# A change to a kernel

A Trainium2 kernel in Tile. Each change is traced through the code before it is run; then its result is given, and at the end why.

## The inputs

From the reference program:

~~~python
D_MODEL = 1024
BATCH = 1
SEQ = 4096
DEPTH = 1
HEAD_DIM = 64
ATTN_WIDTH = D_MODEL // 2
N_ATTN_HEADS = ATTN_WIDTH // HEAD_DIM
SG_WIDTH = D_MODEL // 2
SG_GROUP_DIM = 64
N_SG_GROUPS = SG_WIDTH // SG_GROUP_DIM
SG_CHUNK = 128
MEM_WIDTH = D_MODEL // 2
N_MEM_HEADS = 4
MEM_HEAD_DIM = MEM_WIDTH // N_MEM_HEADS
N_MEM = 256
D_MIX = ATTN_WIDTH + SG_WIDTH + MEM_WIDTH
IN_WIDTHS = (ATTN_WIDTH, ATTN_WIDTH, ATTN_WIDTH, ATTN_WIDTH,
             2 * SG_WIDTH, SG_WIDTH,
             MEM_WIDTH, MEM_WIDTH)
IN_WIDTH = sum(IN_WIDTHS)
DILATED_CONFIGS = ((128, 1), (512, 4), (2048, 16))
BAND_BLOCK = 64
N_REL_BUCKETS = 32
REL_MAX_DISTANCE = 1024
EPS = 1e-6
NEG_BIG = -1e30
kernel_name = "hybrid_dilated_sgu_memory_layer"
_first_inputs = setup_inputs
_narrow_inputs = setup_inputs
~~~

The reference program's inputs, by name, type and shape:

~~~text
x: float32 [1, 4096, 1024]
mem: float32 [1, 256, 1024]
norm_g: float32 [1, 1024]
mem_norm_g: float32 [1, 1024]
w_in: float32 [1, 1024, 4608]
sg_ln_g: float32 [1, 512]
sg_ln_b: float32 [1, 512]
sg_w: float32 [1, 8, 128, 128]
sg_b: float32 [1, 8, 128]
w_mem_kv: float32 [1, 1024, 1024]
w_out: float32 [1, 1536, 1024]
rel_bias: float32 [32, 8]
final_norm_g: float32 [1024]
~~~

## The kernel

This version passes the check below. Parts that the changes do not touch are left out, as marked.

~~~python
import math
from contextlib import ExitStack
import numpy as np
import concourse.bass as bass
import concourse.tile as tile
from concourse import mybir
from concourse.masks import make_identity
F32 = mybir.dt.float32
F32R = mybir.dt.float32r
AF = mybir.ActivationFunctionType
ALU = mybir.AluOpType
AX = mybir.AxisListType
PSUM = bass.MemoryType.PSUM
DRAM = bass.MemoryType.DRAM
S = 4096
D = 1024
KT = 8
P = 128
TT = 512
NT = S // TT
NR = 16
NI = 256
HI = 128
NH = 8
HD = 64
CFG = (1, 4, 16)
EPS = 1e-6
NEG = -1e30
RL = 384
def f(ap):
    return ap.bitcast(F32)
def sig(t, r4):
    return t.rearrange("p (u a b i) -> p a u i b", a=4, b=4, i=4)[:, r4]
def nat(t, r4):
    return t.rearrange("p (u i b a) -> p a u i b", a=4, b=4, i=4)[:, r4]
class Builder:
    def __init__(self, ctx, tc, a):
        self.ctx, self.tc, self.nc, self.a = ctx, tc, tc.nc, a
        nc = self.nc
        self.const = ctx.enter_context(tc.tile_pool(name="const", bufs=1))
        self.dram = ctx.enter_context(tc.tile_pool(name="dram", bufs=1, space=DRAM))
        c = self.const
        self.ident = c.tile([P, P], F32, name="ident")
        make_identity(nc, self.ident)
        self.mhalf = c.tile([P, 8], F32, name="mhalf")
        nc.gpsimd.memset(self.mhalf, -1.0)
        nc.scalar.activation(self.mhalf, self.mhalf, AF.Copy, scale=0.5)
        self.g_in = c.tile([P, KT], F32, name="g_in")
        nc.sync.dma_start(self.g_in, a["norm_gT"])
        self.g_q = c.tile([P, KT], F32, name="g_q")
        nc.vector.tensor_scalar_mul(self.g_q, self.g_in, HD ** -0.5)
        self.g_mem = c.tile([P, KT], F32, name="g_mem")
        nc.sync.dma_start(self.g_mem, a["mem_norm_gT"])
        self.rs_x = c.tile([P, S // P], F32, name="rs_x")
        self.rs_m = c.tile([P, 2], F32, name="rs_m")
        def dt(name, shape):
            t = self.dram.tile(shape, F32, name=name)
            setattr(self, name, t)
        dt("qH", [512, S])
        dt("qL", [512, S])
        dt("kH", [512, S])
        dt("kL", [512, S])
        dt("v1", [S, NH * 2 * HD])
        dt("v4", [S, NH * 2 * HD])
        dt("vF", [S, NH * HD])
        dt("rD", [1, S])
        dt("rM", [1, 256])
        dt("ysg", [S, 512])
        dt("ymT", [512, S])
        dt("GT", [512, S])
        dt("oH", [512, S])
        dt("oL", [512, S])
        dt("lD", [NH, S])
        dt("iD", [NH, S])
        dt("rowD", [3, NH, RL])
        dt("tabD", [NH, P, 3 * 256])
    def after(self, inst, prev):
        if prev is not None:
            self.tc.add_manual_dep(inst.ins, prev.ins.name, mybir.DependencyInfo(mybir.DependencyClass.NoSync, mybir.DependencyReason.DATA),
                                   reason="order")
    def rsqrt(self, out, ss, n, pool):
        nc = self.nc
        w = ss.shape[1]
        t = pool.tile([P, 8], F32, name="rsq_t", tag="rsq_t", bufs=2)
        nc.vector.tensor_scalar(t[:, :w], ss, 1.0 / n, EPS, ALU.mult, ALU.add)
        nc.gpsimd.tensor_tensor(out, t[:, :w], self.mhalf[:, :w], ALU.pow)
    def bias_tables(self, p, pp):
        nc, a = self.nc, self.a
        rb = p.tile([33, NH], F32, name="rb", bufs=1)
        nc.sync.dma_start(rb[:32], a["rel_bias"])
        nc.gpsimd.memset(rb[32:33], NEG)
        for c in range(3):
            oh = p.tile([33, RL], F32, name="oh", bufs=2)
            nc.sync.dma_start(oh, a["onehot"][:, c, :])
            yield
            ps = pp.tile([P, 512], F32, name="btps", tag="misc", bufs=1)
            nc.tensor.matmul(ps[:NH, :RL], rb, oh, start=True, stop=True)
            rows = p.tile([NH, RL], F32, name="rows", bufs=2)
# ... lines 99 to 101 left out
        for i in range(3 * NH + 2):
            yield
            if i < 3 * NH:
                c, h = divmod(i, NH)
                raws[i] = p.tile([P, 256], F32, name="btraw", bufs=3)
                src = self.rowD[c, h]
                nc.sync.dma_start(raws[i], bass.AP(src.tensor, src.offset, [[1, P], [1, 256]]))
            if i >= 2:
                c, h = divmod(i - 2, NH)
                nr = NR // CFG[c]
                tab = p.tile([P, 256], F32, name="bttab", bufs=2)
# ... lines 113 to 123 left out
    def load_w_kt(self, i, src, g, kt):
        nc = self.nc
        pool = self.px if i == 0 else self.pw
        raw = self.px.tile([P, 512], F32, name="raw", tag="raw", bufs=5)
        nc.sync.dma_start(raw, src[kt * P:(kt + 1) * P, :])
        h = pool.tile([P, 512], F32R, name="wh", tag="wh%d" % i, bufs=8)
        lo = pool.tile([P, 512], F32R, name="wl", tag="wl%d" % i, bufs=8)
        nc.scalar.activation(h, raw, AF.Copy, scale=g[:, kt:kt + 1])
        nc.vector.scalar_tensor_tensor(lo, raw, g[:, kt:kt + 1], f(h), ALU.mult, ALU.subtract)
        return h, lo
    def load_w(self, i, src, g):
        hl = [self.load_w_kt(i, src, g, kt) for kt in range(KT)]
        return [x[0] for x in hl], [x[1] for x in hl]
    def w_in(self, c):
        return self.a["w_in"][:, c:c + 512]
    def load_x_kt(self, src, kt, n=TT):
        nc = self.nc
        raw = self.px.tile([P, 512], F32, name="raw", tag="raw", bufs=5)
        nc.sync.dma_start(raw[:, :n], src[kt * P:(kt + 1) * P, :])
        h = self.px.tile([P, TT], F32R, name="xh", tag="xh", bufs=10)
        lo = self.px.tile([P, TT], F32R, name="xl", tag="xl", bufs=10)
        nc.scalar.copy(h[:, :n], raw[:, :n])
        nc.vector.tensor_sub(lo[:, :n], raw[:, :n], f(h[:, :n]))
        return h, lo
    def load_x(self, src, n=TT):
        hl = [self.load_x_kt(src, kt, n) for kt in range(KT)]
        return [x[0] for x in hl], [x[1] for x in hl]
    def mm3(self, out, pairs):
        nc = self.nc
        n = len(pairs)
        for i, ((lh, ll), (rh, rl)) in enumerate(pairs):
            nc.tensor.matmul(out, lh, rh, start=i == 0, stop=False)
            nc.tensor.matmul(out, lh, rl, start=False, stop=False)
            nc.tensor.matmul(out, ll, rh, start=False, stop=i == n - 1)
    def proj_T(self, ps, W, X, cb, n=TT):
        c = slice(cb * P, (cb + 1) * P)
        self.mm3(ps[:, :n], [((W[0][k][:, c], W[1][k][:, c]), (X[0][k][:, :n], X[1][k][:, :n])) for k in range(KT)])
    def proj_N(self, ps, W, X, st):
        c = slice(st * P, (st + 1) * P)
        self.mm3(ps, [((X[0][k][:, c], X[1][k][:, c]), (W[0][k], W[1][k])) for k in range(KT)])
    def split(self, pool, src, shape, tag, bufs, scale=None):
        nc = self.nc
        h = pool.tile(shape, F32R, name=tag + "h", tag=tag + "h", bufs=bufs)
        lo = pool.tile(shape, F32R, name=tag + "l", tag=tag + "l", bufs=bufs)
        nc.scalar.copy(h, src)
        nc.vector.tensor_sub(lo, src, f(h))
        return h, lo
    def proj_T_outer(self, pss, W, X, cbs, mid=None):
        for k in range(KT):
            for ps, cb in zip(pss, cbs):
                c = slice(cb * P, (cb + 1) * P)
                for i, (l, r) in enumerate(((W[0][k][:, c], X[0][k]), (W[0][k][:, c], X[1][k]), (W[1][k][:, c], X[0][k]))):
                    self.nc.tensor.matmul(ps, l, r, start=k == 0 and i == 0, stop=k == KT - 1 and i == 2,
                                          skip_group_check=True)
    def pass_a(self):
        nc, tc, a = self.nc, self.tc, self.a
        with tc.tile_pool(name="pa", bufs=2, reuse_waits="tile") as p, \
                tc.tile_pool(name="ppa", bufs=2, space=PSUM, reuse_waits="tile") as pp:
            def acc():
                return pp.tile([P, 512], F32, name="acc", tag="acc", bufs=7)
            def values(T, X, rs):
                for j in range(4):
                    ps = acc()
                    self.proj_N(ps, self.Wv, X, j)
                    t = p.tile([P, TT], F32, name="t")
                    nc.vector.tensor_scalar_mul(t, ps, rs[:, j:j + 1])
                    vt = p.tile([P, NH, 2, HD], F32R, name="vt")
                    tv = t.rearrange("p (h e) -> p h e", e=HD)
                    nc.scalar.copy(vt[:, :, 0, :], tv)
                    nc.vector.tensor_sub(vt[:, :, 1, :], tv, f(vt[:, :, 0, :]))
                    tok = slice(T * TT + j * P, T * TT + (j + 1) * P)
                    vv = f(vt).rearrange("p h s e -> p (h s e)")
                    nc.sync.dma_start(self.v1[tok, :], vv)
                    for u in range(2):
                        U = 8 * T + 2 * j + u
# ... lines 199 to 201 left out
                        nc.sync.dma_start(bass.AP(self.vF.tensor, self.vF.offset + U * 4 * 512,
                                                  [[NI * 512, 16], [512, 4], [1, 512]]), t[hp])
            def mem_rstd():
                ss = p.tile([P, 4], F32, name="ss")
                for j in range(2):
                    self.sumsq(p, ss, j, a["mem"][j * P:(j + 1) * P, :])
                self.rsqrt(self.rs_m, ss[:, :2], D, p)
            bt = self.bias_tables(p, pp)
            for T in range(NT):
# ... lines 211 to 215 left out
                else:
                    X = self.load_x(xs)
                ss = p.tile([P, 4], F32, name="ss")
# ... lines 219 to 227 left out
                rsb = self.bcast(p, pp.tile([P, 512], F32, name="pr", tag="misc", bufs=1), rs, 4)
# ... lines 229 to 232 left out
                rsn = p.tile([1, TT], F32, name="rsn")
# ... lines 234 to 239 left out
                for W, done, dh, dl in ((Wq, pq, self.qH, self.qL), (Wk, pk, self.kH, self.kL)):
                    for cb in range(4):
# ... lines 242 to 246 left out
                        t = p.tile([P, TT], F32, name="t")
# ... lines 248 to 262 left out
    def sumsq(self, p, ss, j, src):
        xn = p.tile([P, D], F32, name="xn")
        self.nc.sync.dma_start(xn, src)
        self.nc.scalar.activation(xn, xn, AF.Square, accum_out=ss[:, j:j + 1])
    def bcast(self, p, pr, rs, n):
        for j in range(n):
            self.nc.tensor.matmul(pr[:, j * P:(j + 1) * P], rs[:, j:j + 1].broadcast_to([P, P]), self.ident,
                                  start=True, stop=True)
        rsb = p.tile([P, TT], F32, name="rsb", bufs=2)
        self.nc.scalar.copy(rsb[:, :n * P], pr[:, :n * P])
        return rsb
    def pass_b(self):
        nc, tc, a = self.nc, self.tc, self.a
        w_in = a["w_in"]
        with tc.tile_pool(name="pb", bufs=1, reuse_waits="tile") as p, tc.tile_pool(name="ppb", bufs=2, space=PSUM, reuse_waits="tile") as pp:
            rsn = p.tile([P, S // P], F32, name="rsn")
            nc.sync.dma_start(rsn, self.rD.rearrange("a (c p) -> p (a c)", p=P), allow_slow_non_contiguous=True)
            raw = p.tile([P, 8, P], F32, name="sgraw", tag="u")
            nc.sync.dma_start(raw, a["sg_wT"])
            sw = self.split(p, raw, [P, 8, P], "sgw", 1)
            sgb = p.tile([P, 8], F32, name="sgb")
            nc.sync.dma_start(sgb, a["sg_bT"])
            lng = p.tile([P, 512], F32, name="lng")
            nc.sync.dma_start(lng, a["sg_ln_g"].broadcast_to([P, 512]))
            lnb = p.tile([P, 512], F32, name="lnb")
            nc.sync.dma_start(lnb, a["sg_ln_b"].broadcast_to([P, 512]))
            W = {0: self.Wvv}
            for T in range(NT):
                X = self.load_x(a["xT"][:, T * TT:(T + 1) * TT])
                vvh = p.tile([P, 4, 512], F32R, name="vvh")
                vvl = p.tile([P, 4, 512], F32R, name="vvl")
                u = p.tile([P, 4, 512], F32, name="u", tag="u")
                for j in range(4):
                    rs = rsn[:, 4 * T + j:4 * T + j + 1]
                    ps = pp.tile([P, 512], F32, name="acc", tag="acc", bufs=4)
                    self.proj_N(ps, W[0], X, j)
                    t = p.tile([P, 512], F32, name="t", tag="t1", bufs=3)
                    nc.scalar.activation(t, ps, AF.Gelu_apprx_tanh, scale=rs)
                    st = p.tile([P, 6], F32, name="st", bufs=2)
                    nc.vector.bn_stats(st, t)
                    mv = p.tile([P, 2], F32, name="mv", bufs=2)
                    nc.vector.bn_aggr(mv, st)
                    rv = p.tile([P, 1], F32, name="rv", bufs=2)
# ... lines 306 to 315 left out
                for j in range(4):
                    rs = rsn[:, 4 * T + j:4 * T + j + 1]
                    ps = pp.tile([P, 512], F32, name="acc", tag="acc", bufs=4)
                    self.proj_N(ps, W[1], X, j)
                    nc.scalar.activation(u[:, j, :], ps, AF.Gelu_apprx_tanh, scale=rs)
                for j in range(4):
                    rs = rsn[:, 4 * T + j:4 * T + j + 1]
                    ps = pp.tile([P, 512], F32, name="acc", tag="acc", bufs=4)
                    self.proj_N(ps, W[2], X, j)
                    t = p.tile([P, 512], F32, name="t", tag="t1", bufs=3)
                    nc.scalar.activation(t, ps, AF.Silu, scale=rs)
                    nc.vector.tensor_mul(u[:, j, :], u[:, j, :], t)
                for g in range(8):
                    if g % 2 == 0:
                        pm = pp.tile([P, 2, 256], F32, name="pm", bufs=2)
# ... lines 331 to 335 left out
    def pass_c(self, env):
        nc, tc, a = self.nc, self.tc, self.a
        sc = 128 ** -0.5
        with tc.tile_pool(name="pc", bufs=1, reuse_waits="tile") as p, \
                tc.tile_pool(name="ppc", bufs=2, space=PSUM, reuse_waits="tile") as pp:
            kmh = p.tile([P, 4, 256], F32R, name="kmh")
            kml = p.tile([P, 4, 256], F32R, name="kml")
            vmh = p.tile([P, 2, 512], F32R, name="vmh")
            vml = p.tile([P, 2, 512], F32R, name="vml")
            def block(W, X, cb, rsb):
                ps = pp.tile([P, 512], F32, name="acc", tag="acc", bufs=3)
                self.proj_T(ps, W, X, cb)
                t = p.tile([P, TT], F32, name="t", bufs=2)
                nc.vector.tensor_mul(t, ps, rsb)
                return t
            def scores(m, q):
                prs = []
                for s2 in range(2):
                    ps = pp.tile([P, 2, 256], F32, name="s", tag="s", bufs=2)
# ... lines 355 to 357 left out
                    mx = p.tile([P, 2], F32, name="mx", bufs=2)
                    nc.vector.tensor_reduce(mx, ps, AX.X, ALU.max)
                    nc.vector.tensor_scalar_mul(mx, mx, -sc)
                    pr = p.tile([P, 2, 256], F32, name="pr", bufs=3)
                    l = p.tile([P, 2], F32, name="l", bufs=2)
# ... lines 363 to 366 left out
                    for e in range(2):
                        nc.vector.tensor_scalar_mul(pr[:, e, :], pr[:, e, :], l[:, e:e + 1])
                    prs.append(pr)
                return prs
            def transposes(prs):
                pts = []
                for mt in range(2):
                    pt = pp.tile([P, 512], F32, name="pt", tag="pt", bufs=2)
                    for s in range(4):
                        nc.tensor.transpose(pt[:, s * P:(s + 1) * P], prs[s // 2][:, s % 2, mt * P:(mt + 1) * P], self.ident)
                    pts.append(self.split(p, pt, [P, 512], "pt", 2))
                return pts
            def values(m, pts, sil, ts_):
                rows = slice(m * P, (m + 1) * P)
                om = pp.tile([P, 512], F32, name="om", bufs=1)
                self.mm3(om, [((vmh[:, mt, rows], vml[:, mt, rows]), pts[mt]) for mt in range(2)])
                y = p.tile([P, TT], F32, name="y", bufs=2)
                nc.vector.tensor_mul(y, om, sil)
                nc.sync.dma_start(self.ymT[rows, ts_], y)
            def acc(m=0):
                return pp.tile([P, 512], F32, name="acc", tag="acc", bufs=3)
            X = self.load_x(a["memT"], 256)
# ... lines 389 to 398 left out
            W = self.load_w(0, a["w_kv"][:, 512:1024], self.g_mem)
            rsb = self.bcast(p, acc(), rs, 2)
            for m in range(4):
                t = p.tile([P, TT], F32, name="t", bufs=2)
# ... lines 403 to 405 left out
            for j in range(2):
                ps = acc()
                self.proj_N(ps, W, X, j)
                t = p.tile([P, TT], F32, name="t", bufs=2)
# ... lines 410 to 414 left out
            for T in range(NT):
                ts_ = slice(T * TT, (T + 1) * TT)
                X = self.load_x(a["xT"][:, ts_])
                rsb = p.tile([P, TT], F32, name="rsb", bufs=2)
                nc.sync.dma_start(rsb, self.rD[:, ts_].broadcast_to([P, TT]))
                for m in range(4):
# ... lines 421 to 425 left out
                    sil = p.tile([P, TT], F32, name="sil", bufs=3)
# ... lines 427 to 438 left out
    def pass_g(self, env):
        nc, a = self.nc, self.a
        X = self.load_x(a["xT"][:, :TT])
        for T in range(NT):
            ts_ = slice(T * TT, (T + 1) * TT)
            p, hl = None, []
            for m in range(4):
                if p is not env["p"]:
                    p = env["p"]
                    rsb = p.tile([P, TT], F32, name="rsb", bufs=2)
# ... lines 449 to 466 left out
                if T < NT - 1 and m >= 2:
                    for kt in ((0, 1), range(2, KT))[m - 2]:
                        hl.append(self.load_x_kt(a["xT"][:, (T + 1) * TT:(T + 2) * TT], kt))
                t = p.tile([P, TT], F32, name="t", bufs=env["t"])
                nc.vector.tensor_mul(t, ps, rsb)
# ... lines 472 to 474 left out
            X = [x[0] for x in hl], [x[1] for x in hl]
    def attention(self, gates, env, right):
        nc, tc, a = self.nc, self.tc, self.a
        LAG = 5
        units = [(h, half) for h in range(NH) for half in range(2)]
        with tc.tile_pool(name="te", bufs=1, reuse_waits="tile") as te, \
                tc.tile_pool(name="atp", bufs=2, space=PSUM, reuse_waits="tile") as pp, \
                tc.tile_pool(name="atd", bufs=2, space=DRAM) as pd, ExitStack() as late, ExitStack() as mid:
# ... lines 483 to 485 left out
            def groups(half):
                out = []
                for c, d in enumerate(CFG):
                    nr = NR // d
                    w = P // nr
                    for g in range(4):
                        blks = []
                        for jj in range(4):
# ... lines 494 to 497 left out
                            else:
                                cls, J = 4 * g + jj, half
                            nu = 2 * NI // w
                            u0, u1 = max(0, 2 * J - 1), min(nu, 2 * J + 3)
                            r0 = cls if c < 2 else g + 4 * jj
                            blks.append(dict(cls=cls, J=J, u0=u0, u1=u1, o=u0 - (2 * J - 1), n=64 * (u1 - u0),
                                             nA=64 * (2 * J + 1 - u0), nB=64 * (u1 - 2 * J - 1), r0=r0))
                        out.append(dict(c=c, d=d, nr=nr, w=w, g=g, blks=blks, cols=[(4 * g + jj, 16 + 4 * jj + g, 32 + 4 * jj + g)[c] for jj in range(4)]))
                return [out[4 * c + g] for g in range(4) for c in (0, 2, 1)]
            def alloc_unit(u):
                h, half = units[u]
                e = {}
                if half == 0:
                    p = (te, tl)[h % 2]
                    e["k"] = p.tile([P, S], F32R, name="k")
                    e["tab"] = p.tile([P, 3, 256], F32, name="tab")
                else:
                    e["k"], e["tab"] = st[u - 1]["k"], st[u - 1]["tab"]
                p = (te, tl)[u % 2]
                e["qhh"] = p.tile([P, S // 2], F32R, name="qhh")
                e["ql"] = p.tile([P, S // 2], F32R, name="ql")[:HD]
                e["mcol"] = te.tile([P, 48], F32, name="mcol", bufs=2)
# ... lines 520 to 522 left out
            def alloc_out(u):
                e = st[u]
                e["lcol"] = tl.tile([P, 48], F32, name="lcol", bufs=2)
                if u:
                    e["oacc"] = tl.tile([P, S // 2], F32, name="oacc", bufs=2)
                nc.gpsimd.memset(e["oacc"], 0.0)
            def load_unit(u):
                h, half = units[u]
                e = st[u]
                hs = slice(h * HD, (h + 1) * HD)
                qs = slice(half * 2048, (half + 1) * 2048)
                L = [(e["qhh"][:HD], self.qH[hs, qs]), (e["qhh"][HD:], self.qH[hs, qs]), (e["ql"], self.qL[hs, qs])]
                if half == 0:
                    for c in range(2):
                        cs = slice(c * 2048, (c + 1) * 2048)
                        L += [(e["k"][:HD, cs], self.kH[hs, cs]), (e["k"][HD:, cs], self.kL[hs, cs])]
                    L.append((e["tab"], self.tabD[h].rearrange("p (c k) -> p c k", c=3)))
                return [lambda o=o, i=i: nc.sync.dma_start(f(o) if o.dtype == F32R else o, i) for o, i in L]
            def stage1(u, gi, b2):
                e = st[u]
                half = units[u][1]
                G = e["groups"][gi]
                c, d, nr, w = G["c"], G["d"], G["nr"], G["w"]
                if b2 == 0:
                    n_ = max(B["n"] for B in G["blks"])
                    nb = (13 + LAG) // 3
                    e["ring"][gi] = te.tile([P, 4, n_], F32, name="ring", tag="ring%d" % n_, bufs=nb if n_ < 256 else 13 + LAG - nb)
                ring = e["ring"][gi]
                ps = pp.tile([P, 2, 256], F32, name="s", tag="s", bufs=3)
                for b1 in range(2):
                    B = G["blks"][2 * b2 + b1]
# ... lines 554 to 565 left out
                for b1 in range(2):
                    bi = 2 * b2 + b1
                    B = G["blks"][bi]
# ... lines 569 to 577 left out
            def dram4(dr):
                return bass.AP(dr.tensor, dr.offset, [[4, P], [512, 4], [1, 4]])
            def gather(e, col, tag, XQ):
                ps = pp.tile([P, 512], F32, name="x", tag="s" if tag == "m" else "pt", bufs=3)
                nc.tensor.transpose(ps[:16, :P], col[:, 0:16], self.ident)
                p = te if tag == "m" else tl
                rows = p.tile([16, P], F32, name="rows", tag=tag + "rows", bufs=2)
                nc.vector.tensor_copy(rows, ps[:16, :P])
                dr = pd.tile([2, 2048], F32, name=tag + "D", tag=tag + "D")
# ... lines 587 to 589 left out
                t2 = p.tile([P, 2, 16], F32, name="t2", tag=tag + "t2", bufs=2)
                XQ.dma_start(t2, dr.rearrange("c (i r) -> i c r", r=16))
                return t2
            def max_1(u):
                st[u]["t2"] = gather(st[u], st[u]["mcol"], "m", nc.sync)
            def max_2(u):
                e = st[u]
                t = te.tile([P, 16], F32, name="tx", bufs=2)
                self.after(nc.vector.tensor_max(t, e["mcol"][:, 32:48], e["t2"][:, 1, :]), self.last_dve)
                nc.vector.tensor_max(t, t, e["t2"][:, 0, :])
                negm = te.tile([P, 48], F32, name="negm", bufs=2)
                nc.vector.tensor_scalar_mul(negm[:, 32:48], t, -1.0)
                dr = pd.tile([2048], F32, name="nmD")
                XQ = nc.sync
                XQ.dma_start(dr.rearrange("(i r) -> i r", r=16), negm[:, 32:48])
                rows = te.tile([16, P], F32, name="nrows", bufs=2)
# ... lines 606 to 609 left out
            def max_3(u):
                e = st[u]
                ps = pp.tile([P, 512], F32, name="x", tag="s", bufs=3)
                self.after(nc.tensor.transpose(ps[:, :16], e["nrows"], self.ident[:16, :16]), self.last_pe)
                nc.vector.tensor_copy(e["negm"][:, 0:16], ps[:, :16])
            def load_v(u, gi):
                e = st[u]
                h, half = units[u]
                G = e["groups"][gi]
                d, nr, w, blks = G["d"], G["nr"], G["w"], G["blks"]
                if G["c"] < 2:
                    vt = te.tile([P, 5, P], F32R, name="vt", bufs=4)
# ... lines 622 to 624 left out
                    def ld(part, n, U, t, cnt):
                        if d == 4:
                            off = self.v4.offset + (blks[0]["cls"] * 1024 + U * 64) * 1024 + h * P
                            nc.sync.dma_start(f(vt[part:part + n, t:t + cnt, :]),
                                              bass.AP(self.v4.tensor, off, [[1024, n], [P * 1024, cnt], [1, P]]))
                        else:
                            off = self.v1.offset + U * 64 * 1024 + h * P
                            nc.sync.dma_start(f(vt[part:part + n, t:t + cnt, :]),
                                              bass.AP(self.v1.tensor, off, [[1024, n], [P * 1024, cnt], [1, P]]))
                    ld(0, P, U0 + 2 * t0, t0, t1 - t0)
                    if t0 == 1:
                        ld(0, 64, 0, 0, 1)
                    if t1 == 4:
                        ld(64, 64, U0 + 8, 4, 1)
                    e["v", gi] = vt
                else:
                    vz, hz = self.vz[self.nz], self.hz[self.nz]
                    self.nz = (self.nz + 1) % len(self.vz)
                    def src(i, n, j0):
                        return bass.AP(self.vF.tensor, self.vF.offset + ((4 * G["g"] + j0) * NI + i) * 512 + h * HD,
                                       [[512, n], [2 * NI * 512, 2], [1, HD]])
                    nc.sync.dma_start(vz[:, 1 + 2 * (1 - half)::4], src(64, P, 1 - half))
                    for k in range(2):
# ... lines 648 to 652 left out
            def exps(u, gi, b2):
                e = st[u]
                G = e["groups"][gi]
# ... lines 656 to 660 left out
                elif u + gi:
                    e["p", gi] = tm.tile([P, 4, 256], F32, name="p", bufs=3)
# ... lines 663 to 670 left out
            def transposes(u, gi, b2):
                e = st[u]
                half = units[u][1]
                G = e["groups"][gi]
# ... lines 675 to 678 left out
                def part(bi, which):
                    B = blks[bi]
                    if c < 2:
                        return pt_[:, bi, :P] if which == 0 else pt_[:, bi, B["n"] - P:B["n"]]
                    return pt_[:, 192 * bi + 64 * (bi % 2):192 * bi + 64 * (bi % 2) + P]
                if c < 2:
                    if b2 == 0:
                        ph = e.pop("ph", None) or tm.tile([P, 4, 2, P], F32R, name="ph", bufs=2)
                        e["pt", gi] = (ph, tm.tile([P, 4, 2, P], F32R, name="pl", bufs=2))
                    ph, pl = e["pt", gi]
                    pt = pp.tile([P, 4, P], F32, name="pt", bufs=3)
# ... lines 690 to 699 left out
                else:
                    if b2 == 0:
                        pf = tm.tile([P, 4, P], F32, name="pf", bufs=1)
                        pt = pp.tile([P, 4, P], F32, name="pt", bufs=3)
# ... lines 704 to 707 left out
                    else:
                        pq = tm.tile([P, 2, P], F32, name="pq", bufs=1)
                        pt = pp.tile([P, 4, P], F32, name="pt", bufs=3)
# ... lines 711 to 716 left out
            def pv(u, gi):
                e = st[u]
                G = e["groups"][gi]
                c, blks, g = G["c"], G["blks"], G["g"]
                o = pp.tile([P, 512], F32, name="o", bufs=2)
                if c < 2:
                    vt = e.pop(("v", gi))
                    phf, plf = [x.rearrange("p a b q -> p (a b q)") for x in e.pop(("pt", gi))]
                    for t in range(5):
# ... lines 726 to 732 left out
                        for x, src in enumerate((phf, plf)):
                            nc.tensor.matmul(o[:, o0:o1], vt[r0:r1, t, :], src[r0:r1, c0:c1], start=t == 0 and x == 0,
                                             stop=t == 4 and x == 1, skip_group_check=True)
                    dst = e["oacc"][:, 512 * g:512 * (g + 1)] if c == 0 else e["oacc"][:, g::4]
# ... lines 737 to 751 left out
            def finish(u):
                e = st.pop(u)
                h, half = units[u]
                XQ = nc.gpsimd if u < len(units) - 2 else nc.sync
                hs = slice(h * HD, (h + 1) * HD)
                for dst, rows in ((self.oH, slice(0, HD)), (self.oL, slice(HD, P))):
                    XQ.dma_start(dst[hs, half * 2048:(half + 1) * 2048], e["oacc"][rows])
                t2 = gather(e, e["lcol"], "l", XQ)
                t = tl.tile([P, 16], F32, name="tl", bufs=2)
                nc.gpsimd.tensor_add(t, e["lcol"][:, 32:48], t2[:, 1, :])
                nc.gpsimd.tensor_add(t, t, t2[:, 0, :])
                XQ.dma_start(self.lD[h, half * 2048:(half + 1) * 2048].rearrange("(i r) -> i r", r=16), t)
            n1 = 12 * len(units)
            pend = []
            def next_unit(u):
                alloc_unit(u)
                pend.extend(load_unit(u))
            def step1(a1, b2):
                u, gi = divmod(a1, 12)
                if gi == 4 and b2 == 0 and 0 < u < len(units) - 1:
                    next_unit(u + 1)
                if pend:
                    pend.pop(0)()
                stage1(u, gi, b2)
                if gi == 11 and b2 == 1:
                    max_1(u)
            def slot(n, fill):
                if 0 <= n + 3 < n1:
                    load_v(*divmod(n + 3, 12))
                s1 = [(self.a1 + b2 // 2, b2 % 2) for b2 in range(4)]
                if self.a1 < n + 12 + LAG and n not in (1, 4):
                    s1 = s1[:2], s1[2:]
                else:
                    s1 = s1[:1], s1[1:2]
                for b2 in range(2):
                    if 0 <= n < n1:
                        transposes(*divmod(n, 12), b2)
                    m2, m3 = n + LAG - 1, n + 1
                    if b2 == 1 and 12 <= m2 < n1 and m2 % 12 == 0:
                        max_2(m2 // 12)
                    if b2 == 0 and 12 <= m3 < n1 and m3 % 12 == 0:
                        max_3(m3 // 12)
                    for a1, b in s1[b2]:
                        if a1 < n1:
                            step1(a1, b)
                            self.a1 = a1 + b
                    if 0 <= n + 1 < n1:
                        exps(*divmod(n + 1, 12), b2)
                    fill()
                if 0 <= n - 1 < n1:
                    u, gi = divmod(n - 1, 12)
                    pv(u, gi)
                    if gi == 11:
                        finish(u)
            ET = mybir.EngineType
            with tc.manual_schedule(engines={ET.PE, ET.Activation, ET.DVE}):
                with tc.tile_pool(name="pg", bufs=2, reuse_waits="tile") as pg:
                    env["p"], env["t"] = pg, 3
                    env["acc"] = lambda m: pp.tile([P, 512], F32, name="acc", tag="pt", bufs=3) if m < 3 else \
                        pp.tile([P, 512], F32, name="acc", tag="o", bufs=2)
                    done = 0
                    for i, _ in enumerate(gates):
                        if i == 3:
                            alloc_unit(0)
                            pend.extend(load_unit(0))
                        if 3 <= i < 8 and pend:
                            pend.pop(0)()
                            if pend:
                                pend.pop(0)()
                        while done < 24 and done < (i - 8) * 2:
                            step1(*divmod(done, 2))
                            done += 1
                        if i == 22:
                            max_2(0)
                        if i == 25:
                            max_3(0)
                        if i == 26:
                            right.close()
                            tl = late.enter_context(tc.tile_pool(name="tl", bufs=1, side="right", reuse_waits="tile"))
                            st[0]["oacc"] = tl.tile([P, S // 2], F32, name="oacc", bufs=2)
                            next_unit(1)
                            while pend:
                                pend.pop(0)()
                            load_v(0, 0)
            with tc.manual_schedule(engines={ET.PE, ET.Activation, ET.DVE}):
                self.a1 = 12
                tm = mid.enter_context(tc.tile_pool(name="tm", bufs=1, side="right", reuse_waits="tile"))
                self.nz = 0
                st[0]["ph"] = tm.tile([P, 4, 2, P], F32R, name="ph", bufs=2)
                st[0]["p", 0] = tm.tile([P, 4, 256], F32, name="p", bufs=3)
                self.vz = [tm.tile([P, 9, HD], F32, name="vz%d" % i) for i in range(2)]
                self.hz = [tm.tile([P, 2, P], F32, name="hz%d" % i) for i in range(2)]
                for t in self.vz + self.hz:
                    nc.gpsimd.memset(t, 0.0)
                load_v(0, 1)
                out = Output(self, te, tl, pp, late, mid)
                for n in range(-1, n1 + 2):
                    slot(n, out.fill)
                    out.beside(n - n1)
                out.run(a["out"])
LOAD_W = [-29, -28, -27, -26, -23, -22, -21, -20, -17, -16, -13, -12, -10, -9, -7, -6, -5, -4, -3, -1]
SPLIT_W = [-27, -26, -25, -24, -21, -20, -16, -14, -13, -11, -10, -8, -7, -5, -4, -2, -1, 0, 1]
class Output:
    def __init__(self, b, te, tl, pp, late, mid):
        self.b, self.nc, self.a = b, b.nc, b.a
        self.te, self.tl, self.pp, self.late, self.mid = te, tl, pp, late, mid
        self.W = [([None] * 12, [None] * 12) for _ in range(2)]
        self.filler = iter(())
        self.Y = [[None] * 2 for _ in range(3)]
    def weights(self, i):
        kt, cg = self.todo[i]
        raw = self.raw[i % 4]
        self.b.after(self.nc.sync.dma_start(raw, self.a["w_out"][kt * P:(kt + 1) * P, cg * 512:(cg + 1) * 512]), self.b.last_dve)
    def split_w(self, i, fast=False):
        nc = self.nc
        kt, cg = self.todo[i]
        h, lo = self.W[cg][0][kt], self.W[cg][1][kt] = next(self.place)
        raw = self.raw[i % 4]
        if fast:
            nc.scalar.copy(h, raw)
            nc.vector.tensor_sub(lo, raw, f(h))
        else:
            nc.gpsimd.tensor_copy(h, raw)
            nc.gpsimd.tensor_sub(lo, raw, f(h))
    def places(self):
        te = self.te
        def several(tag, n):
            t = te.tile([P, 2 * n, 512], F32R, name="w" + tag, tag=tag)
            for i in range(n):
                yield t[:, 2 * i], t[:, 2 * i + 1]
        yield from several("k", 4)
        yield from several("ql", 2)
        for _ in range(12):
            t = te.tile([P, 2, 512], F32R, name="wring", tag="ring256", bufs=12)
            yield t[:, 0], t[:, 1]
        for _ in range(3):
            yield [te.tile([P, 512], F32R, name="wr", tag="ring192", bufs=6) for _ in range(2)]
        yield [te.tile([P, 512], F32R, name="wv", tag="vt", bufs=4) for _ in range(2)]
        for i in range(2):
            t = self.p.tile([P, 2, 512], F32R, name="wp%d" % i)
            yield t[:, 0], t[:, 1]
    def beside(self, n):
        te, tl = self.te, self.tl
        if n < -29:
            return
        if n == -29:
            self.place = self.places()
            raw = te.tile([P, 4, 512], F32, name="raw", tag="qhh")
            self.raw = [raw[:, i] for i in range(4)]
            self.todo = [(kt, cg) for rg in (1, 2, 0) for cg in range(2) for kt in range(4 * rg, 4 * rg + 4)]
        if n in LOAD_W:
            self.weights(LOAD_W.index(n))
        if n in SPLIT_W:
            self.split_w(SPLIT_W.index(n))
        if n == -16:
            k = tl.tile([P, 2, 4, 512], F32R, name="sg", tag="k")
            self.sg = [k[:, i] for i in range(2)]
            self.mm = [tl.tile([P, 4, 512], F32R, name="mm" + t, tag=t) for t in ("qhh", "ql")]
            self.sgn = [p.tile([P, 512], F32, name="sgn", tag="tab") for p in (te, tl)]
            self.load_sg(0)
            ym = f(self.sg[1]).rearrange("p (i a) b -> p i (a b)", i=4)
            self.ym = [ym[:, i].rearrange("p (b t) -> p b t", t=NI) for i in range(2)]
            self.load_mm(0)
        if n == -14:
            self.prep_sg(0)
            self.load_sg(1)
            self.accs = [self.pp.tile([P, 512], F32, name="acc", tag="s", bufs=3) for _ in range(3)]
            self.filler = self.partial()
        if n == -12:
            self.prep_mm(0)
        if n == -10:
            self.load_l(0)
        if n == -7:
            self.inv_l(0)
        if n == -8:
            self.aa = [tl.tile([P, 4, 512], F32R, name="aa", tag="oacc", bufs=2)]
        if n == -6:
            self.att = []
            for i, t in enumerate((self.mm[1], self.sg[1])):
                t = f(t).rearrange("p j (b t) -> p j b t", t=NI)
                self.att.append([t[:, j] for j in range(4)])
                self.load_att(0, self.att[i], slice(2 * i, 2 * i + 2))
        if n == -4:
            sc = [te.tile([P, 2, NI], F32, name="sc", tag="ring192", bufs=6) for _ in range(2)]
            self.prep = [self.prep_att(0, self.att[i], slice(2 * i, 2 * i + 2), sc, self.nc.vector) for i in range(2)]
        for i in range(2):
            if n in (i - 4, i - 3):
                next(self.prep[i], None)
    def partial(self):
        for rg in (1, 2):
            for i in (0, 2, 1):
                yield from self.mms(self.accs[i], 0, i // 2, i % 2, (rg,))
    def fill(self):
        for _ in range(2):
            m = next(self.filler, None)
            if m:
                m()
    def inv_l(self, half):
        self.nc.vector.reciprocal(self.lt, self.lt)
        self.nc.sync.dma_start(self.half_l(self.b.iD, half), self.lt)
    def load_l(self, half):
        self.lt = self.tl.tile([P, P], F32, name="lt", bufs=1)
        self.nc.sync.dma_start(self.lt, self.half_l(self.b.lD, half))
    def half_l(self, t, half):
        return t.rearrange("h (a t) -> h a t", t=P)[:, 16 * half:16 * half + 16, :]
    def load_sg(self, r):
        ysr = self.b.ysg.rearrange("(r i) d -> r i d", r=NR)
        for hf in range(2):
            self.nc.sync.dma_start(self.sgn[hf], ysr[r, hf * P:(hf + 1) * P, :])
    def prep_sg(self, r):
        nc = self.nc
        t = self.sg[r % 2].rearrange("p (s a) (b t) -> p s (a b) t", s=2, t=NI)
        for c2 in range(2):
            ps = self.pp.tile([P, 2, NI], F32, name="tp", tag="pt", bufs=3)
            for c1 in range(2):
                for hf in range(2):
                    cb = 2 * c2 + c1
                    nc.tensor.transpose(ps[:, c1, hf * P:(hf + 1) * P], self.sgn[hf][:, cb * P:(cb + 1) * P], self.b.ident)
            h, lo = t[:, 0, 2 * c2:2 * c2 + 2], t[:, 1, 2 * c2:2 * c2 + 2]
            nc.scalar.copy(h, ps)
            nc.vector.tensor_sub(lo, ps, f(h))
        self.Y[1][r % 2] = t[:, 0], t[:, 1]
    def load_mm(self, r):
        for i in range(2):
            self.nc.sync.dma_start(self.ym[i], self.cols(self.b.ymT, r)[:, 2 * i:2 * i + 2])
    def cols(self, t, r):
        return t[:, r * NI:(r + 1) * NI].rearrange("(b p) t -> p b t", p=P)
    def prep_mm(self, r):
        t = self.mm[r % 2].rearrange("p (s a) (b t) -> p s (a b) t", s=2, t=NI)
        for i in range(2):
            h, lo = t[:, 0, 2 * i:2 * i + 2], t[:, 1, 2 * i:2 * i + 2]
            self.nc.scalar.copy(h, self.ym[i])
            self.nc.vector.tensor_sub(lo, self.ym[i], f(h))
        self.Y[2][r % 2] = t[:, 0], t[:, 1]
    def load_att(self, r, at, bs=slice(0, 4)):
        nc, b = self.nc, self.b
        oh, ol, gt, lv = at
        n = bs.stop - bs.start
        for e in range(2):
            src = bass.AP(b.iD.tensor, b.iD.offset + (2 * bs.start + e) * S + r * NI, [[0, HD], [2 * S, n], [1, NI]])
            nc.sync.dma_start(lv[e * HD:(e + 1) * HD], src)
        for t, src in ((gt, b.GT), (oh, b.oH), (ol, b.oL)):
            nc.sync.dma_start(t, self.cols(src, r)[:, bs])
    def prep_att(self, r, at, bs=slice(0, 4), sc=None, nc_mul=None):
        nc = self.nc
        oh, ol, gt, lv = at
        g, o = sc or (gt, oh)
        (nc_mul or nc.gpsimd).tensor_mul(g, gt, lv)
        nc.vector.tensor_add(o, oh, ol)
        nc.vector.tensor_mul(o, o, g)
        yield
        t = self.aa[r % 2].rearrange("p (s a) (b t) -> p s (a b) t", s=2, t=NI)
        nc.scalar.copy(t[:, 0, bs], o)
        nc.vector.tensor_sub(t[:, 1, bs], o, f(t[:, 0, bs]))
        self.Y[0][r % 2] = t[:, 0], t[:, 1]
    def mms(self, ps, r, hf, cg, rgs):
        nc = self.nc
        ts_ = slice(hf * P, (hf + 1) * P)
        wh, wl = self.W[cg]
        for rg in rgs:
            yh, yl = self.Y[rg][r % 2]
            for k in range(4):
                kt = 4 * rg + k
                for i, (l, w) in enumerate(((yh, wh), (yh, wl), (yl, wh))):
                    yield lambda l=l[:, k, ts_], w=w[kt], a=rg == 1 and k + i == 0, o=rg == 0 and k == 3 and i == 2: \
                        nc.tensor.matmul(ps, l, w, start=a, stop=o, skip_group_check=True)
    def load_xt(self, r, hf):
        self.xt[hf] = self.p.tile([P, D], F32, name="xt", bufs=2)
        self.nc.sync.dma_start(self.xt[hf], self.a["x"].rearrange("(r i) d -> r i d", r=NR)[r, hf * P:(hf + 1) * P, :])
    def resid(self, ps, hf, cg):
        x = self.xt[hf][:, cg * 512:(cg + 1) * 512]
        self.nc.vector.tensor_add(x, ps, x)
        if cg == 0:
            self.ss[hf] = self.p.tile([P, 2], F32, name="ss", bufs=2)
        junk = self.pp.tile([P, 512], F32, name="junk", tag="o", bufs=2)
        self.nc.scalar.activation(junk, x, AF.Square, accum_out=self.ss[hf][:, cg:cg + 1])
    def norm(self, out, r, hf):
        nc, p, xt = self.nc, self.p, self.xt[hf]
        ss = p.tile([P, 1], F32, name="st", bufs=2)
        nc.vector.tensor_add(ss, self.ss[hf][:, 0:1], self.ss[hf][:, 1:2])
        rs = p.tile([P, 1], F32, name="rs", bufs=2)
        self.b.rsqrt(rs, ss, D, p)
        nc.vector.scalar_tensor_tensor(xt, xt, rs, self.fg, ALU.mult, ALU.mult)
        nc.sync.dma_start(out.rearrange("(r i) d -> r i d", r=NR)[r, hf * P:(hf + 1) * P, :], xt)
        if r < NR - 1:
            self.load_xt(r + 1, hf)
    def run(self, out):
        nc, te, tl = self.nc, self.te, self.tl
        self.mid.close()
        self.p = self.late.enter_context(self.b.tc.tile_pool(name="p3", bufs=1, side="right", reuse_waits="tile"))
        for i in range(20, 23):
            self.weights(i)
        self.split_w(19, True)
        self.weights(23)
        self.aa.append(tl.tile([P, 4, 512], F32R, name="aa", tag="oacc", bufs=2))
        self.ym = [te.tile([P, 2, NI], F32, name="ym", tag="vt", bufs=4) for _ in range(2)]
        self.fg = self.p.tile([P, D], F32, name="fg")
        nc.sync.dma_start(self.fg, self.a["final_g"].broadcast_to([P, D]))
        self.xt, self.ss = [None, None], [None, None]
        for hf in range(2):
            self.load_xt(0, hf)
        for m in self.filler:
            m()
        self.load_mm(1)
        for i in range(20, 24):
            self.split_w(i, True)
        def att():
            return [self.p.tile([P, 4, NI], F32, name=n) for n in ("oh", "ol", "gt", "lv")]
        at = att()
        self.load_att(1, at)
        for r in range(NR):
            for i in range(4):
                hf, cg = divmod(i, 2)
                if r == 0 and i < 3:
                    ps, rgs = self.accs[i], (0,)
                else:
                    ps, rgs = self.pp.tile([P, 512], F32, name="acc", tag="s", bufs=3), (1, 2, 0)
                for m in self.mms(ps, r, hf, cg, rgs):
                    m()
                self.resid(ps, hf, cg)
                if i == 0 and r < NR - 1:
                    self.prep_sg(r + 1)
                    self.prep_mm(r + 1)
                    if r < NR - 2:
                        self.load_sg(r + 2)
                        self.load_mm(r + 2)
                    if r == 2:
                        self.load_l(1)
                        self.inv_l(1)
                if i == 1:
                    self.norm(out, r, 0)
                    if r < NR - 1:
                        for _ in self.prep_att(r + 1, at):
                            pass
                        if r < NR - 2:
                            at = att()
                            self.load_att(r + 2, at)
            self.norm(out, r, 1)
def build(tc, a, phases="ABCT3", dump=None):
    with ExitStack() as ctx:
        b = Builder(ctx, tc, a)
        with ExitStack() as right:
            b.px = right.enter_context(tc.tile_pool(name="px", bufs=2, side="right", reuse_waits="tile"))
            env = {}
            with tc.tile_pool(name="pw", bufs=2, reuse_waits="tile") as b.pw:
                b.pass_a()
                b.pass_b()
                gates = b.pass_g(env)
                for _ in b.pass_c(env):
                    next(gates)
            b.attention(gates, env, right)
        if dump:
            for k, v in dump.items():
                tc.nc.sync.dma_start(v, getattr(b, k))
def t5_bucket(rel):
    half = 16
    max_exact = half // 2
    ret = (rel > 0).astype(np.int32) * half
    n = np.abs(rel)
    large = max_exact + (np.log(np.maximum(n, 1).astype(np.float32) / max_exact)
                         / math.log(1024 / max_exact) * (half - max_exact)).astype(np.int32)
    large = np.minimum(large, half - 1)
    return (ret + np.where(n < max_exact, n, large)).astype(np.int32)
def onehot():
    o = np.zeros((33, 3, RL), np.float32)
    for c, d in enumerate(CFG):
        rel = 191 - np.arange(RL)
        ok = np.abs(rel) <= 64
        bk = np.where(ok, t5_bucket(rel * d), 32)
        o[bk, c, np.arange(RL)] = 1.0
    return o
def arrange(inputs):
    i = {k: np.asarray(v) for k, v in inputs.items()}
    x = np.ascontiguousarray(i["x"][0])
    xT = np.ascontiguousarray(x.T)
    return {
        "x": x,
        "xT": xT,
        "x_s": np.ascontiguousarray(x.reshape(64, 4, 4, 4, D).transpose(0, 3, 2, 1, 4).reshape(S, D)),
        "xT_s": np.ascontiguousarray(xT.reshape(D, 64, 4, 4, 4).transpose(0, 1, 4, 3, 2).reshape(D, S)),
        "mem": np.ascontiguousarray(i["mem"][0]),
        "memT": np.ascontiguousarray(i["mem"][0].T),
        "norm_gT": np.ascontiguousarray(i["norm_g"][0].reshape(KT, P).T),
        "mem_norm_gT": np.ascontiguousarray(i["mem_norm_g"][0].reshape(KT, P).T),
        "w_in": np.ascontiguousarray(i["w_in"][0]),
        "sg_ln_g": np.ascontiguousarray(i["sg_ln_g"]),
# ... lines 1138 to 1146 left out
_OUT_SHAPE = (S, D)
def kernel(**inputs):
# ... lines 1149 to 1153 left out
    for name, arr in arrs.items():
        arrays[f"in_{name}"] = arr
        a[name] = nc.dram_tensor(f"in_{name}", arr.shape, mybir.dt.from_np(arr.dtype), kind="ExternalInput").ap()
    a["out"] = nc.dram_tensor("out_y", _OUT_SHAPE, F32, kind="ExternalOutput").ap()
# ... lines 1158 to 1162 left out
~~~

## The check

Each version is built for the chip and then run in the instruction-level simulator with its race detector on. The run must end, and the outputs must be finite and agree with the reference within bounds. A version can fail by a data race, a semaphore race, a deadlock, NaN or inf, wrong values, a read of memory that it has not written, or a refusal by the build. The simulator fills memory that was never written with NaN and refuses most reads of bytes that still belong to an earlier tile. Tile gives a tile its slot at its first write; tiles of one tag take their slots in the order in which the code first writes them, while other ready work may be reordered; a deadlock over slots is found when the kernel is built. The race detector takes semaphore waits and drains, with what follows from them, as order. Queue order serves between TensorE's matmuls and transposes, except in the row-tile case below; on another engine it does not order a compute instruction's write after an earlier compute instruction's read, whatever the distance. It also counts as data races, when nothing orders them, two engines on one PSUM bank and 32-partition quadrant, reads included; two matmuls from different row tiles of one tiling mode into one bank and quadrant; and two Pool instructions in which different Q7 cores both read or both write the same 16 partitions, the cores being counted from each operand's start partition. A wait on an engine's compute instruction covers its earlier compute instructions. Most reads of SBUF or PSUM bytes last written under another tensor's name are refused, padding included.

## Change 1, to the kernel above

~~~diff
--- before.py
+++ after.py
@@ -849,7 +849,7 @@
                     slot(n, out.fill)
                     out.beside(n - n1)
                 out.run(a["out"])
-LOAD_W = [-29, -28, -27, -26, -23, -22, -21, -20, -17, -16, -13, -12, -10, -9, -7, -6, -5, -4, -3, -1]
+LOAD_W = [-29, -28, -27, -26, -23, -22, -21, -20, -17, -16, -13, -12, -10, -9, -7, -6, -5, -4, -3, -1, 0, 1, -1, 0]
 SPLIT_W = [-27, -26, -25, -24, -21, -20, -16, -14, -13, -11, -10, -8, -7, -5, -4, -2, -1, 0, 1]
 class Output:
     def __init__(self, b, te, tl, pp, late, mid):
@@ -860,6 +860,8 @@
         self.Y = [[None] * 2 for _ in range(3)]
     def weights(self, i):
         kt, cg = self.todo[i]
+        if i >= 22:
+            self.raw[i % 4] = self.te.tile([P, 512], F32, name="raw", tag="vt", bufs=4)
         raw = self.raw[i % 4]
         self.b.after(self.nc.sync.dma_start(raw, self.a["w_out"][kt * P:(kt + 1) * P, cg * 512:(cg + 1) * 512]), self.b.last_dve)
     def split_w(self, i, fast=False):
@@ -899,8 +901,9 @@
             raw = te.tile([P, 4, 512], F32, name="raw", tag="qhh")
             self.raw = [raw[:, i] for i in range(4)]
             self.todo = [(kt, cg) for rg in (1, 2, 0) for cg in range(2) for kt in range(4 * rg, 4 * rg + 4)]
-        if n in LOAD_W:
-            self.weights(LOAD_W.index(n))
+        for i in range(24):
+            if LOAD_W[i] == n:
+                self.weights(i)
         if n in SPLIT_W:
             self.split_w(SPLIT_W.index(n))
         if n == -16:
@@ -1039,10 +1042,7 @@
         nc, te, tl = self.nc, self.te, self.tl
         self.mid.close()
         self.p = self.late.enter_context(self.b.tc.tile_pool(name="p3", bufs=1, side="right", reuse_waits="tile"))
-        for i in range(20, 23):
-            self.weights(i)
         self.split_w(19, True)
-        self.weights(23)
         self.aa.append(tl.tile([P, 4, 512], F32R, name="aa", tag="oacc", bufs=2))
         self.ym = [te.tile([P, 2, NI], F32, name="ym", tag="vt", bufs=4) for _ in range(2)]
         self.fg = self.p.tile([P, D], F32, name="fg")
~~~

### Trace

1. The diff, hunk by hunk.
 - `LOAD_W` gains entries 20 to 23 with values 0, 1, -1, 0.
 - `weights(i)` for i >= 22 rebinds `self.raw[i % 4]` to a new [P, 512] F32 tile of `te`, tag "vt", bufs=4.
 - `beside` runs i over 0..23 and calls `weights(i)` where `LOAD_W[i] == n`.
 - `run` loses the calls `weights(20..22)` and `weights(23)`; `split_w(19, True)` stays.

2. Reach of the new entries. n1 = 12 * 16 = 192 and `for n in range(-1, n1 + 2)` ends at 193, so `beside` last gets 1. All 24 loads are issued: at n = -1, loads 19 and 22; at n = 0, loads 20 and 23; at n = 1, load 21. LOAD_W has 24 entries, so no index error.

3. Do the moved loads 20 and 21 overwrite rows still to be read? Load 20 writes raw[0], last read by split 16 at n = -1, issued earlier. Load 21 writes raw[1], last read by split 17 at n = 0, also earlier. Tile sees these as WAR on the same "qhh" tile and generates the waits. Both are consumed in `run` by `split_w(20)` and `split_w(21)`. Closed.

4. What does rebinding raw[2] at n = -1 do to split 18? Load 18 ran at n = -3 into the old row 2. `SPLIT_W[18]` is 1, so `raw = self.raw[i % 4]` at n = 1 picks raw[2], by then the "vt" tile holding weight 22. Likewise load 23 at n = 0 rebinds raw[3], and `split_w(19, True)` in `run` reads weight 23.

5. Which weights are these? `todo` runs rg 1, 2, 0, each cg 0 then 1, four kt: index 18 is (2, 0), 19 is (3, 0), 22 is (2, 1), 23 is (3, 1). So W[0] for kt 2 and 3 would hold columns 512:1024 of w_out instead of 0:512. That would give finite wrong values, if the program gets built.

6. Slots of tag "vt" in `te`, four in all, in order of first write. `groups` returns c in the order 0, 2, 1, so c < 2 tiles near the end belong to groups 186, 188, 189, 191. Their `pv` calls run in slots 187, 189, 190, 192.
 - raw22 is first written at n = -1, after slot 191: the slot of group 186 is free.
 - raw23 is first written at n = 0: group 188's slot is free.
 - The two `ym` tiles are written by `load_mm(1)` in `run`: they take those of 189 and 191, both finished by then.
 A 2048-byte raw tile fits the 2560-byte [P, 5, P] slot.

7. Who comes next on this tag? Places in order: "k" gives 4 (splits 0-3), "ql" 2 (4-5), "ring256" 12 (6-17), "ring192" 3 (18-20), then `te.tile([P, 512], F32R, name="wv", tag="vt", bufs=4)` twice for split 21, then `wp0`, `wp1` for 22 and 23. Thus split 21 needs two more "vt" slots, while raw22, raw23, ym0 and ym1 hold all four. Before the change only ym and wv, four tiles, followed the attention tiles.

8. Can a holder release before split 21? The `ym` tiles are refilled and read by `load_mm(r + 2)` and `prep_mm(r + 1)` through r = 14; all that follows split 21. raw22 is read by `split_w(22, True)` and raw23 by `split_w(23, True)`, and `for i in range(20, 24)` writes both after split 21. A release depends on all accessors of its tile.

9. Could split 22 be moved ahead of split 21? Its output `wp0` lies in another pool, so data alone would permit it. But both are `nc.scalar.copy` and `nc.vector.tensor_sub`, and `run` is inside `tc.manual_schedule(engines={ET.PE, ET.Activation, ET.DVE})`, which keeps Activation and DVE in written order. Activation's copy into the first wv tile waits for raw22's slot; raw22's release waits for Activation's later copy of split 22. That is a cycle. Even granting a release of raw22, the second wv tile meets the same wait on raw23.

10. Other places: `self.last_dve` is used as before; new operands are DMA into SBUF and reads by ScalarE and VectorE, all legal. The hidden lines of `load_v` do not alter the count, since `bufs=4` and the tile are printed.

11. Weighing. Two faults are present: the slot cycle at split 21, and the swapped raws of splits 18 and 19. The cycle is fixed by program order and is found while the kernel is built, so it comes before any value is computed. The forecast is a deadlock over the "vt" slots, with wrong values only if the scheduler could escape it.

Verdict before the run: it deadlocks (chance of passing: 2 in 100).

### Result

The version deadlocked.

~~~text
DeadlockException: Deadlock detected!
Tile wv_24815 (needed by I-24817, InstTensorCopy from kernel.py::873) is waiting for a slot of tag 'vt' of pool 'te' (bufs=4); all of that tag's slots are held by raw_24729, raw_24766, ym_24789, ym_24790.
Tile xt_24895 (needed by I-24896, InstDMACopy from kernel.py::1023) is waiting for a slot of tag 'xt' (without tag= or offset=, a tile's tag is its name) of pool 'p3' (bufs=2); all of that tag's slots are held by xt_24793, xt_24795.
Tile gt_24904 (needed by I-24908, InstDMACopy from kernel.py::997) is waiting for a slot of tag 'gt' (without tag= or offset=, a tile's tag is its name) of pool 'p3' (bufs=1); all of that tag's slots are held by gt_24827.
Tile oh_24902 (needed by I-24909, InstDMACopy from kernel.py::997) is waiting for a slot of tag 'oh' (without tag= or offset=, a tile's tag is its name) of pool 'p3' (bufs=1); all of that tag's slots are held by oh_24825.
Tile ol_24903 (needed by I-24910, InstDMACopy from kernel.py::997) is waiting for a slot of tag 'ol' (without tag= or offset=, a tile's tag is its name) of pool 'p3' (bufs=1); all of that tag's slots are held by ol_24826.
Tile lv_25098 (needed by I-25099, InstDMACopy from kernel.py::995) is waiting for a slot of tag 'lv' (without tag= or offset=, a tile's tag is its name) of pool 'p3' (bufs=1); all of that tag's slots are held by lv_24905.
If the tiles on a line above must be live at the same time, raise bufs= for their tag or give some of them another tag.
  line 1158, in kernel: with tile.TileContext(nc) as tc:
~~~

## Trying a fix

Steps 7 to 9 found it: wv_24815, needed by I-24817, is split 21's tile; raw_24729, raw_24766, ym_24789 and ym_24790 are the four holders. With four slots and the `ym` tiles kept ahead of the splits, both raws need their last reads before wv's first write. Steps 4 and 5 require separate list entries for them.

~~~diff
--- before.py
+++ after.py
@@ -862,6 +862,6 @@
         kt, cg = self.todo[i]
         if i >= 22:
-            self.raw[i % 4] = self.te.tile([P, 512], F32, name="raw", tag="vt", bufs=4)
-        raw = self.raw[i % 4]
+            self.raw.append(self.te.tile([P, 512], F32, name="raw", tag="vt", bufs=4))
+        raw = self.raw[i - 18 if i >= 22 else i % 4]
         self.b.after(self.nc.sync.dma_start(raw, self.a["w_out"][kt * P:(kt + 1) * P, cg * 512:(cg + 1) * 512]), self.b.last_dve)
     def split_w(self, i, fast=False):
@@ -869,5 +869,5 @@
         kt, cg = self.todo[i]
         h, lo = self.W[cg][0][kt], self.W[cg][1][kt] = next(self.place)
-        raw = self.raw[i % 4]
+        raw = self.raw[i - 18 if i >= 22 else i % 4]
         if fast:
             nc.scalar.copy(h, raw)
@@ -889,8 +889,8 @@
         for _ in range(3):
             yield [te.tile([P, 512], F32R, name="wr", tag="ring192", bufs=6) for _ in range(2)]
-        yield [te.tile([P, 512], F32R, name="wv", tag="vt", bufs=4) for _ in range(2)]
         for i in range(2):
             t = self.p.tile([P, 2, 512], F32R, name="wp%d" % i)
             yield t[:, 0], t[:, 1]
+        yield [te.tile([P, 512], F32R, name="wv", tag="vt", bufs=4) for _ in range(2)]
     def beside(self, n):
         te, tl = self.te, self.tl
@@ -1054,5 +1054,5 @@
             m()
         self.load_mm(1)
-        for i in range(20, 24):
+        for i in (22, 23, 20, 21):
             self.split_w(i, True)
         def att():
~~~

Splits 22, 23 and 20 now fill the last ring192 pair, wp0 and wp1, so both raws are released before split 21 first writes wv. Four vt slots suffice, with ym keeping two. Appended entries 4 and 5 leave rows 2 and 3 to splits 18 and 19. Space is unchanged. The other waits in the message look like followers of wv; a hidden fault in the earlier loads is the remaining risk. Chance of passing: 88 in 100.

The patched version passed the check.

The pass confirms that four "vt" slots suffice once splits 22 and 23 are written before split 21, and that the values agree; the patched version was not run on a chip. The patch cures the slot cycle and adds no wait for its own sake. All early loads stay, and `load_mm(1)` keeps its place ahead of splits 20 to 23. The list index that parts the raws of splits 18 and 19 had no run of its own. The feared fault in the earlier loads did not show.

## Why change 1 failed

The deciding rule is stated in the check: tiles of one tag are first written in the order in which the code writes them, and a deadlock over slots is found at build. The count of holders comes from the code. Before the change, only `ym`, `ym`, `wv`, `wv` followed the attention tiles on this tag: four tiles, whose slots the last `pv` calls free. That rule alone does not close the cycle, since split 22 writes a tile of another tag. The cycle also needs the written order on Activation and DVE, which step 9 takes from `tc.manual_schedule`. The printed text does not state that order, but the holders in the message agree with it.

On a chip. The build stops while the instructions are being ordered, so no program exists and nothing reaches a chip.

The trace in hindsight. The forecast was right. Step 7 decided it with its count; steps 8 and 9 showed that no holder can leave. One detail of step 8 is false: "refilled and read by `load_mm(r + 2)` and `prep_mm(r + 1)` through r = 14". The refill under `if r < NR - 2` ends at r = 13; only `prep_mm` reaches 14. The conclusion stands. Step 10's "reads by ScalarE and VectorE" is incomplete: split 18 at n = 1 reads the rebound raw[2], and `beside` calls `split_w` without `fast`, so that read is by `nc.gpsimd`. It is legal and written before split 21, so the cycle is unaffected. Step 9's second wait, on raw23, was not reached in the failing build. Its remark that data alone would permit split 22 ahead of split 21 is borne out by the patched version, which writes them in that order. The swapped raws of step 4 are real by the code, but their wrong values were not run. The patched version lacks them: it appends the two new raws to the list and leaves rows 2 and 3 in place.

To carry over. When a load takes tiles of a shared tag, list that tag's tiles in order of first write. For each tile from there on, the later ones included, check that a slot can be free at its first write: if all slots are held, at least one holder's last access must be able to run without waiting for that write, be it through data, through an engine's kept order or in any other way. When a buffer in a list indexed by `i % 4` is rebound, check which earlier index is still unread.
